# A change to a kernel

A Trainium2 kernel in raw Bass. Each change is traced through the code before it is run; then its result is given, and at the end why.

## The inputs

From the reference program:

~~~python
D_MODEL = 1024
BATCH = 1
SEQ = 512
DEPTH = 1
DEC_BATCH = 8
DEC_SEQ = 8
PAST_LEN = 4096
PAGE_SIZE = 128
ATT_HEADS = 4
ATT_HEAD_DIM = 64
ATT_V_DIM = 2 * ATT_HEAD_DIM
ATT_WIDTH = ATT_HEADS * ATT_V_DIM
SSD_HEADS = 8
SSD_HEAD_DIM = 64
SSD_WIDTH = SSD_HEADS * SSD_HEAD_DIM
SSD_GROUPS = 2
D_STATE = 128
CONV_W = 4
CONV_DIM = SSD_WIDTH + 2 * SSD_GROUPS * D_STATE
SSD_CHUNK = 128
MIX_WIDTH = ATT_WIDTH + SSD_WIDTH
IN_WIDTH = 3 * ATT_WIDTH + SSD_WIDTH + CONV_DIM + SSD_HEADS
SPLITS = [ATT_WIDTH, 2 * ATT_WIDTH, 3 * ATT_WIDTH, 3 * ATT_WIDTH + SSD_WIDTH,
          3 * ATT_WIDTH + SSD_WIDTH + CONV_DIM]
D_FF = 4 * D_MODEL
N_BUCKETS = 32
MAX_DISTANCE = 128
MAX_EXACT = N_BUCKETS // 2
Q_BLOCK = 128
EPS = 1e-6
kernel_name = "hymba_diffattn_ssd_decoder_step"
F32 = jnp.float32
~~~

The reference program's inputs, by name, type and shape:

~~~text
x_prompt: float32 [1, 512, 1024]
x_sample: float32 [8, 8, 1024]
cache_k: float32 [1, 320, 128, 4, 2, 64]
cache_v: float32 [1, 320, 128, 4, 128]
state_conv: float32 [1, 8, 3, 1024]
state_ssm: float32 [1, 8, 8, 64, 128]
page_table: int32 [8, 32]
c_prompt: float32 [1, 1024]
c_sample: float32 [8, 1024]
rel_bias: float32 [32, 4]
w_ada: float32 [1, 1024, 6144]
b_ada: float32 [1, 6144]
g_mix: float32 [1, 1024]
g_ffn: float32 [1, 1024]
w_in: float32 [1, 1024, 3080]
w_out: float32 [1, 1024, 1024]
lam_q1: float32 [1, 64]
lam_k1: float32 [1, 64]
lam_q2: float32 [1, 64]
lam_k2: float32 [1, 64]
subln_g: float32 [1, 128]
conv_w: float32 [1, 4, 1024]
conv_b: float32 [1, 1024]
dt_bias: float32 [1, 8]
a_log: float32 [1, 8]
d_skip: float32 [1, 8]
ssd_norm_g: float32 [1, 512]
w_up: float32 [1, 1024, 4096]
w_down: float32 [1, 4096, 1024]
g_final: float32 [1024]
~~~

## The kernel

This version passes the check below. Parts that the changes do not touch are left out, as marked.

~~~python
from contextlib import ExitStack
import concourse.bass as bass
from concourse import mybir
F32 = mybir.dt.float32
F32R = mybir.dt.float32r
I32 = mybir.dt.int32
ALU = mybir.AluOpType
ACT = mybir.ActivationFunctionType
AX = mybir.AxisListType.X
P = 128
D = 1024
KT = D // P
TP, NB, DT = 512, 8, 8
TS = NB * DT
T = TP + TS
HF = T // 2
MT = TP // P
PAGES, PAGE = 32, 128
H, HD, VD = 4, 64, 128
SH, SP_, NS, GR = 8, 64, 128, 2
CONV = SH * SP_ + 2 * GR * NS
XT_, BT_ = 4, 4
NF = 4 * D // P
# ... lines 24 to 28 left out
IP = 4
# ... lines 30 to 47 left out
def program(nc, a, o, scratch):
    ctx = ExitStack()
    with ctx:
        def sb(name, shape):
            return ctx.enter_context(nc.sbuf_tensor(name, shape, F32))
        sems = {}
        def S(name):
            if name not in sems:
                sems[name] = ctx.enter_context(nc.semaphore(name))
            return sems[name]
# ... lines 58 to 62 left out
        def twin(name, shape):
            with ExitStack() as place:
                rounded = place.enter_context(nc.sbuf_tensor(name + "_r", shape, F32R))
            return sb(name, shape), rounded
        ring, ring_r = twin("ring", [P, SLOTS * SLOT])
        xT, xT_r = twin("xT", [P, KT, T])
        hT, hT_r = twin("hT", [P, KT, T])
        mix, mix_r = twin("mix", [P, KT, T])
        cst = sb("cst", [P, K_N])
        cols = sb("cols", [P, NROW])
        mod = sb("mod", [P, 48, 9])
        g1 = sb("g1", [P, KT, 9])
        g2 = sb("g2", [P, KT, 9])
        rs = sb("rs", [P, T])
        cT = sb("cT", [P, KT, 9])
        small = sb("small", [P, 64])
        rows = sb("rows", [SH, 3, T])
        tok = sb("tok", [P, 5, 3, SH])
        dec = sb("dec", [P, SH, MT + NB])
        arena, arena_r = twin("arena", [P, 27230])
        def at(off, *shape, parts=P, of=arena):
            n = 1
            for s in shape:
                n *= s
            v = of[0:parts, off:off + n]
            if len(shape) == 2:
                v = v.rearrange("p (a b) -> p a b", b=shape[1])
            if len(shape) == 3:
                v = v.rearrange("p (a b c) -> p a b c", b=shape[1], c=shape[2])
            if len(shape) == 4:
                v = v.rearrange("p (a b c d) -> p a b c d", b=shape[1], c=shape[2], d=shape[3])
            return v
        def at_r(off, *shape):
# ... lines 96 to 136 left out
        hdec = sb("hdec", [P, 4, NB])
        NK = PAGES * PAGE
        DEC = 8448
        kts = at(DEC, 2, H, IP * PAGE)
        sc = at(DEC + 4096, NK + TS)
        pr = at(DEC + 8256, NK + TS)
        pT = at(DEC + 12416, 2, IP * P)
# ... lines 144 to 146 left out
        sel = g1[:, :, :].rearrange("p a b -> p (a b)")[:, 0:NB * H]
        xtok2 = at(8192, 5, D)
        UH = NF // 2
        u = at(0, UH, T)
        ul, uh = at_r(0, UH, T), at_r(UH * T, UH, T)
        hh_ffn = at_r(2 * UH * T, KT, T)
        wh_ffn = at_r(2 * UH * T + KT * T, 2, SLOT)
        hh_in, hl = xT_r, hT_r
        wh_in = [at_r(TMP + 2048, SLOT), at_r(TMP + 7640, SLOT)]
        wdth, wdtl = at_r(TMP + 11440, KT, SH), at_r(TMP + 9856, KT, SH)
        mh, ml = hT_r, mix_r
        odt = at(14000, 2, H * TS)
        ytok = at(0, 2, D)
        ident = cst[:, K_ID:K_ID + P]
        ones = cst[:, K_ONE:K_ONE + P]
        bk = [ctx.enter_context(nc.psum_tensor(f"bank{i}", [P, 512], F32)) for i in range(8)]
        n_in = 12
        N_ADA1, N_ADA2 = 8, 16
# ... lines 165 to 171 stand in the diff
        I_UP = I_OUT + 4
        N_FFN = 32
        ring_sem = [S(f"ring_loaded{k}") for k in range(SLOTS)]
        def landed(n):
            def upto(lo, hi, inc):
                hi = min(hi, n + 1)
                return sum(inc for m in range(lo, hi) if m % SLOTS == n % SLOTS) if hi > lo else 0
            return upto(0, I_DEC, 16) + upto(I_DEC, I_OUT, 16 * IP) + upto(I_OUT, I_UP + N_FFN + SLOTS, 16)
        def slot_r(n):
            return ring_r[:, (n % SLOTS) * SLOT:(n % SLOTS + 1) * SLOT]
        def slot(n):
            return ring[:, (n % SLOTS) * SLOT:(n % SLOTS + 1) * SLOT]
        def split(n):
# ... lines 185 to 198 left out
        def arrived(eng, n, i=0, step=0):
            per = landed(n + step) - landed(n) if step else 0
            eng.wait_ge(ring_sem[n % SLOTS], i * per + landed(n) if step else landed(n))
        def rows4(dram, r0, nk, c0, nc_):
            return dram[r0:r0 + nk * P, c0:c0 + nc_].rearrange("(k p) c -> p k c", p=P)
        def seg(v, s):
            return v[:, s:s + TP], v[:, 3 + TP:XPW].rearrange("p (b w) -> p b w", w=DT + 3)[:, :, s:s + DT]
        sfin = rs[:, 0:512].rearrange("p (t n) -> p t n", t=4)
        block = ctx.enter_context(nc.Block())
        @block.sync
        def _(sp):
            npar = [0]
            def par(dst, src):
                sp.dma_start(dst, src).then_inc(S("params_loaded"), 16)
                npar[0] += 1
            par(crow[0:1, :], a["c_prompt"])
            par(crow[1:9, :], a["c_sample"])
            par(cst[:, :], a["shape_consts"])
            par(newb[:, :, :].rearrange("p b k -> p (b k)"), a["shape_new"])
            par(picks, a["shape_picks"])
            for c0, n, src in ((C_BADA, 48, a["b_ada"][0]), (C_GMIX, 8, a["g_mix"][0]), (C_GFFN, 8, a["g_ffn"][0]),
                               (C_GFIN, 8, a["g_final"]), (C_CB, 8, a["conv_b"][0]), (C_SSD, 4, a["ssd_norm_g"][0]),
                               (C_SUB, 1, a["subln_g"][0])):
                par(vrow[c0:c0 + n, :], src.rearrange("(r c) -> r c", c=P))
            par(vrow[C_CW:C_CW + 32, :], a["conv_w"][0].rearrange("i (r c) -> (i r) c", c=P))
            for j, name in enumerate(("lam_q1", "lam_q2", "lam_k1", "lam_k2")):
                par(small[0:HD, j:j + 1], a[name].rearrange("a b -> b a"))
            for j, name in enumerate(("dt_bias", "a_log", "d_skip")):
                par(small[0:SH, 4 + j:5 + j], a[name].rearrange("a b -> b a"))
            par(small[0:32, 8:12], a["rel_bias"])
            par(scr[0:24, :], a["state_conv"][0].rearrange("b w c -> (b w) c"))
            par(hot[0:33, :, :], a["shape_hot"])
            par(rows[0:SH, 2, :], a["shape_starts"])
            assert npar[0] == N_PAR, npar
            for m in range(MT):
                sp.dma_start(xtok[:, m, :], a["x_prompt"][0, m * P:(m + 1) * P, :]).then_inc(S("x_loaded"), 16)
            sp.dma_start(xtok[0:TS, MT, :], a["x_sample"].rearrange("b t d -> (b t) d")).then_inc(S("x_loaded"), 16)
            def free(n, i=None, step=0):
                if i is not None:
                    sp.wait_ge(S("ring_used"), i * step + (n - SLOTS + 1))
                elif n >= SLOTS:
                    sp.wait_ge(S("ring_used"), n - SLOTS + 1)
            def load(n, src, nk=KT, i=None, step=0):
                free(n, i, step)
                sp.dma_start(slot(n).rearrange("p (k c) -> p k c", k=nk), src).then_inc(ring_sem[n % SLOTS], 16)
# ... lines 244 to 246 left out
            sp.dma_start(wdt[:, :, :], rows4(w_in, 0, KT, 3072, SH)).then_inc(S("wdt_loaded"), 16)
# ... lines 248 to 250 left out
            sp.wait_ge(S("setup_dve"), SETUP_DVE["tables_ready"])
            sp.dma_start(scratch.rearrange("r h t -> h r t"), brow[0:H, :, :]).then_inc(S("tables_stored"), 16)
            sp.wait_ge(S("tables_stored"), 16)
            sp.wait_ge(S("x_free"), 1)
            f0 = bass.AP(scratch.tensor, scratch.offset, [[1, P], [TAB, H], [1, 2 * P]])
            sp.dma_start(wrev, f0).then_inc(S("bias_loaded"), 16)
            sp.wait_ge(S("near_zero"), 1)
            for h in range(H):
                for j in range(2):
                    row = 32 * h + DT * j
                    sp.dma_start(nearr[row:row + DT, :],
                                 bass.AP(scratch.tensor, scratch.offset + h * TAB + OFF - (DT - 1),
                                         [[1, DT], [1, NBIAS]])).then_inc(S("bias_loaded"), 16)
            for n in range(SLOTS, n_in):
                load(I_IN + n, rows4(w_in, 0, KT, in_order[n] * IT, IT))
            with sp.Fori(0, N_ADA2 // SLOTS) as i:
                for k in range(SLOTS):
                    load(I_ADA2 + k, w_ada[:, bass.ds((i * SLOTS + (N_ADA1 + k)) * IT, IT)]
                         .rearrange("(k p) c -> p k c", p=P), i=i, step=SLOTS)
            kc, vc = a["cache_k"], a["cache_v"]
            pt = a["page_table"]
            numbers = {}
            def pages(n, what, b, i=None, step=0):
                g = int(what[1:])
                if g % 4 == 0:
                    _, numbers[what[0]] = nc.values_load_multi_w_load_instructions(
                        pt[bass.ds(b, 1), g * IP:(g + 4) * IP], engines=[mybir.EngineType.SP],
                        min_val=0, max_val=N_POOL - 1)
                phys = numbers[what[0]][g % 4 * IP:(g % 4 + 1) * IP]
                free(n, i, step)
                src = kc if what[0] == "K" else vc
                for p in range(IP):
                    sp.dma_start(slot(n)[:, p * 512:(p + 1) * 512],
                                 src[bass.ds(phys[p], 1), :, :].rearrange("a p f -> (a p) f"))\
                        .then_inc(ring_sem[n % SLOTS], 16)
            for g in range(8):
                pages(I_DEC + g, f"K{g}", 0)
            with sp.Fori(0, NB - 1) as i:
                for k, what in enumerate(BODY):
                    pages(I_LOOP + k, what, i + 1 if what[0] == "K" else i, i=i, step=16)
            for g in range(8):
                pages(I_LAST + g, f"V{g}", NB - 1)
            for k in range(4):
                load(I_OUT + k, rows4(a["w_out"][0], 0, KT, k * IT, IT))
            for ph in range(2):
                up, down = I_UP + 16 * ph, I_UP + 16 * ph + 8
                with sp.Fori(0, 2) as i:
                    for k in range(4):
                        load(up + k, a["w_up"][0][:, bass.ds((i * 4 + (8 * ph + k)) * IT, IT)]
                             .rearrange("(k p) c -> p k c", p=P), i=i, step=4)
                with sp.Fori(0, 2) as i:
                    for k in range(4):
                        r0 = (2 * ph + k % 2) * D
                        load(down + k, a["w_down"][0][r0:r0 + D, bass.ds((i * 2 + k // 2) * IT, IT)]
                             .rearrange("(k p) c -> p k c", p=P), i=i, step=4)
            for m in range(5):
                sp.wait_ge(S("yt_a"), m + 1)
                sp.wait_ge(S("yt_v"), m + 1)
                n = P if m < MT else TS
                dst = o["y_p"][m * P:(m + 1) * P, :] if m < MT else o["y_s"]
                sp.dma_start(dst, ytok[0:n, m % 2, :]).then_inc(S(f"y_stored{m % 2}"), 16)
            for k, stores in enumerate((3, 2)):
                sp.wait_ge(S(f"y_stored{k}"), 16 * stores)
                sp.wait_ge(S(f"kout_stored{k}"), 16 * stores)
            sp.wait_ge(S("out_stored"), 16 * 8)
        tiles = [("x", c) for c in range(8)] + [("d", 0)] + [("z", t) for t in range(4)]
        tiles += [("q", h) for h in range(4)] + [("k", h) for h in range(4)]
        tiles += [("v", 5 * half + m) for half in range(2) for m in range(5)]
        by_dve = [sum(1 for kind, _ in tiles[:n] if kind not in "v") for n in range(len(tiles) + 1)]
        first = {"x": 0, "z": 4, "q": 6, "k": 8, "v": 10}
        tile_sign, plain = [], 0
        for kind, t in tiles:
            if (kind == "v" and t % 5 == 4) or (kind in "qkzx" and t % 2 == 1):
                tile_sign.append(("ring_used", I_IN + first[kind] + (t // 5 if kind == "v" else t // 2) + 1))
# ... lines 325 to 328 left out
        def _(pool):
# ... lines 330 to 362 left out
            with pool.Fori(0, NB - 1) as i:
                pool.wait_ge(S("s_ps"), i * 8 + 8)
                pool.wait_ge(S("q_ready"), i + 1)
                pool.tensor_copy(qcur[:, :, 0:2 * DT],
                                 qbd[:, bass.ds(i + 1, 1), :, :, :].rearrange("p a h j t -> p (a h) (j t)"))\
# ... lines 368 to 374 left out
        def _(pe):
            mm, tr = pe.matmul, pe.transpose
            def turn_x(k, src):
                pe.wait_ge(S("x_reloaded" if k else "x_loaded"), 16 * 5)
                for m in range(5):
                    n = P if m < MT else TS
                    for half in range(2):
                        w = 2 * m + half
                        if w >= 4:
                            pe.wait_ge(S("xt_a" if half == 0 else "xt_v"), 5 * k + (w - 4) // 2 + 1)
                        for f in range(4):
                            ins = tr(bk[w % 4][:, f * P:f * P + n],
                                     src[0:n, m, (4 * half + f) * P:(4 * half + f + 1) * P], ident[0:n, 0:n])
                        ins.then_inc(S("xt_ps"), 1)
            pe.wait_ge(S("params_loaded"), 16 * N_PAR)
# ... lines 390 to 414 left out
            def norm_sum(k):
                for f in range(KT):
                    pe.wait_ge(S("squares"), KT * k + f + 1)
                    mm(bk[6][:, 0:HF], ones, hT[:, f, 0:HF], start=(f == 0), stop=(f == KT - 1))
                    ins = mm(bk[7][:, 0:HF], ones, hT[:, f, HF:T], start=(f == 0), stop=(f == KT - 1))
# ... lines 420 to 427 left out
            def ada(n0, i):
# ... lines 429 to 433 left out
                for q in range(2):
                    pe.wait_ge(S("ada_sb"), i * 2 + (q + 3))
                    for t in range(4):
                        ins = mm(bk[3][:, bass.ds(i * (8 * 9) + (4 * q + t) * 9, 9)], adas[:, q, t * P:(t + 1) * P],
# ... lines 438 to 443 left out
            def dense(bp, bs, w, c0, m, fs, hi, lo, start=True, stop=True):
                for j, f in enumerate(fs):
                    for k, (a_, b_) in enumerate(((w[0], hi), (w[0], lo), (w[1], hi))):
                        s = start and j == 0 and k == 0
                        e = stop and j == len(fs) - 1 and k == 2
                        mm(bp[0:m, 0:HF], a_[:, j, c0:c0 + m], b_[:, f, 0:HF], start=s, stop=e)
                        ins = mm(bs[0:m, 0:HF], a_[:, j, c0:c0 + m], b_[:, f, HF:T], start=s, stop=e)
                return ins
            def tok_rows():
                pe.wait_ge(S("rows_ready"), 1)
                for m in range(5):
                    n = P if m < MT else TS
                    for r in range(3):
                        ins = tr(bk[6][0:n, (3 * m + r) * SH:(3 * m + r + 1) * SH], rows[0:SH, r, m * P:m * P + n],
# ... lines 458 to 469 left out
            for n, (kind, t) in enumerate(tiles):
                bp, bs = bk[2 * (n % 2)], bk[2 * (n % 2) + 1]
# ... lines 472 to 476 left out
                if kind == "v":
                    half, m = t // 5, t % 5
                    k = I_IN + first["v"] + half
                    r = P if m < MT else TS
                    w = parts(pe, k)
                    for f in range(KT):
                        for j, (x, w_) in enumerate(((hh_in, w[0]), (hh_in, w[1]), (hl, w[0]))):
                            ins = mm(bp[0:r, 0:IT], x[:, f, m * P:m * P + r], w_[:, f, :],
                                     start=(f == 0 and j == 0), stop=(f == KT - 1 and j == 2))
                elif kind == "d":
                    pe.wait_ge(S("wdt_low"), 1)
                    ins = dense(bp, bs, (wdth, wdtl), 0, SH, range(KT), hh_in, hl)
                else:
                    k = I_IN + first[kind] + t // 2
                    w = parts(pe, k)
                    if n == 0:
                        for f in range(KT):
                            pe.wait_ge(S("h_low"), f + 1)
                            ins = dense(bp, bs, [x[:, f:f + 1, :] for x in w], 0, P, (f,), hh_in, hl,
                                        f == 0, f == KT - 1)
                    else:
                        ins = dense(bp, bs, w, (t % 2) * P, P, range(KT), hh_in, hl)
# ... lines 499 to 596 left out
            def bcast(h):
# ... lines 598 to 600 left out
                mm(bk[h % 2][:, :], sel, rows[0:SH, 1, 0:TP], start=True, stop=True)
                mm(bk[2 + h % 2][:, 0:TS], sel, rows[0:SH, 1, TP:T], start=True, stop=True).then_inc(S("cs_bc"), 1)
# ... lines 603 to 640 left out
            for g in range(GR):
                for t in (2 * g, 2 * g + 1):
                    pe.wait_ge(S("ssd_sq"), t + 1)
                    mm(bk[2 * g][:, 0:HF], ones, hT[:, t, 0:HF], start=(t % 2 == 0), stop=(t % 2 == 1))
                    ins = mm(bk[2 * g + 1][:, 0:HF], ones, hT[:, t, HF:T], start=(t % 2 == 0), stop=(t % 2 == 1))
                ins.then_inc(S("ssd_ss"), 1)
            pe.wait_ge(S("bblk_ready"), 1)
            for t in range(4):
                for q in range(2):
                    x = 2 * t + q
                    if x >= 2:
                        pe.wait_ge(S("ssm_sb"), x - 1)
                    mm(bk[4 + q][:, :], xws[:, t * P:(t + 1) * P],
                       bblk[0:TS, t // 2, 4 * q:4 * q + 4, :].rearrange("p b n -> p (b n)"),
# ... lines 655 to 661 stand in the diff
                for p in range(IP):
                    if i is not None or g or p >= 2:
                        pe.wait_ge(S("kt_sb"), items * IP + (p - 1))
# ... lines 665 to 670 stand in the diff
                    pe.wait_ge(S("s_sb"), items - 1)
                pe.wait_ge(S("kt_sb"), items * IP + IP)
                for h in range(H):
                    ins = mm(bk[2 + g % 2][32 * h:32 * h + 32, :], qcur[:, h, :], kts[:, g % 2, h, :],
                             start=True, stop=True)
                ins.then_inc(S("s_ps"), 1)
            def new_scores():
                for h in range(H):
                    ins = mm(bk[7][32 * h:32 * h + 32, 0:TS], qcur[:, h, :], kT[:, h, TP:T], start=True, stop=True)
# ... lines 680 to 686 stand in the diff
                for p in range(IP):
                    for h in range(H):
# ... lines 689 to 698 stand in the diff
                                 vtk[0:TS, MT, h * VD:(h + 1) * VD], start=False, stop=True)
                    ins.then_inc(S("o_ps"), 1)
            def turn_p(g, exps):
                if g % 2 == 0 and g < 8:
                    pe.wait_ge(S("exp_done"), exps + (g // 2 + 1))
                bank = bk[4 + 2 * (g % 2)]
                if g < 8:
                    for p in range(IP):
                        ins = tr(bank[:, p * P:(p + 1) * P], pr[:, (IP * g + p) * P:(IP * g + p + 1) * P], ident)
                else:
                    ins = tr(bank[0:TS, 0:P], pr[:, NK:NK + TS], ident)
                ins.then_inc(S("pt_ps"), 1)
            def combine(i, new):
                pe.wait_ge(S("on_ready"), i + 1)
# ... lines 713 to 737 stand in the diff
            turn_x(1, xtok2)
            pe.wait_ge(S("mix_ready"), 2)
            pe.wait_ge(S("xt_a"), 10)
            pe.wait_ge(S("xt_v"), 10)
            for k in range(4):
                w = parts(pe, I_OUT + k)
                for t in range(2):
                    x = 2 * k + t
                    if x >= 2:
                        pe.wait_ge(S("op_sb"), x - 1)
                    bp, bs = bk[2 * (x % 2)], bk[2 * (x % 2) + 1]
                    dense(bp, bs, w, t * P, P, range(KT), mh, ml)\
                        .then_inc(S("op_ps" if t == 0 else "ring_used"), 1)
            norm_sum(1)
            pe.wait_ge(S("h_low"), 2 * KT)
            for ph in range(2):
                up, down = I_UP + 16 * ph, I_UP + 16 * ph + 8
                with pe.Fori(0, 2) as i:
                    for k in range(4):
                        w = parts(pe, up + k, i, 4)
                        for t in range(2):
                            x = 2 * k + t
                            pe.wait_ge(S("up_sb"), i * 8 + (UH * ph + x + 1))
# ... lines 761 to 771 stand in the diff
                            bp, bs = bk[4 * c + 2 * t], bk[4 * c + 2 * t + 1]
                            ins = dense(bp, bs, w, t * P, P, range(8 * kk, 8 * kk + 8), uh, ul, kk == 0, kk == 1)
                            if t == 1:
                                ins.then_inc(S("ring_used"), 1)
                            elif kk == 1:
                                ins.then_inc(S("down_ps"), 1)
            norm_sum(2)
            pe.wait_ge(S("h_prompt"), 3 * KT)
            for m in range(5):
                n = P if m < MT else TS
                for half in range(2):
                    w = 2 * m + half
                    if w >= 4:
                        pe.wait_ge(S("yt_a" if half == 0 else "yt_v"), (w - 4) // 2 + 1)
                    for k in range(4):
                        ins = tr(bk[w % 4][0:n, k * P:(k + 1) * P], hT[:, 4 * half + k, m * P:m * P + n], ident)
                    ins.then_inc(S("yt_ps"), 1)
        @block.scalar
        def _(act):
            step = Tally(S("act_step"))
            def A(out, in_, f, **kw):
                return act.activation(out, in_, f, **kw)
            act.wait_ge(S("params_loaded"), 16 * N_PAR)
# ... lines 795 to 808 left out
            def norm(k):
# ... lines 810 to 812 left out
                link(act, A(rs[:, 0:HF], bk[6][:, 0:HF], ACT.Ln, scale=1.0 / D, bias=cst_eps), step)
                link(act, A(rs[:, HF:T], bk[7][:, 0:HF], ACT.Ln, scale=1.0 / D, bias=cst_eps), step)
# ... lines 815 to 841 left out
            for n, (kind, t) in enumerate(tiles):
                bp = bk[2 * (n % 2)]
                sign, count = tile_sign[n]
                act.wait_ge(S(sign), count)
                if kind == "q":
                    ins = A(qT[:, t, 0:HF], bp[:, 0:HF], ACT.Copy, scale=HD ** -0.5)
                elif kind == "k":
                    ins = A(kT[:, t, 0:HF], bp[:, 0:HF], ACT.Copy)
                elif kind == "v":
                    half, m = t // 5, t % 5
                    r = P if m < MT else TS
                    ins = A(vtk[0:r, m, half * IT:(half + 1) * IT], bp[0:r, 0:IT], ACT.Copy)
                elif kind == "d":
                    ins = A(rs[0:SH, 0:HF], bp[0:SH, 0:HF], ACT.Identity, bias=small[0:SH, 4:5])
                elif kind == "z":
                    ins = A(zT[:, t, 0:HF], bp[:, 0:HF], ACT.Copy)
                else:
                    ins = A(xp[:, t, 3:3 + HF], bp[:, 0:HF], ACT.Copy)
# ... lines 860 to 876 left out
                if n == 10:
                    act.wait_ge(S("dt_abs"), 1)
                    link(act, A(rows[0:SH, 0, :], rows[0:SH, 0, :], ACT.Exp, scale=-1.0), step)
                    A(rows[0:SH, 0, :], rows[0:SH, 0, :], ACT.Ln, bias=1.0).then_inc(S("dt_ln"), 1)
                if n == 11:
                    act.wait_ge(S("dt_gap"), 1)
                    A(rows[0:SH, 2, :], rows[0:SH, 2, :], ACT.Exp).then_inc(S("dt_w"), 1)
# ... lines 884 to 942 left out
            for g in range(GR):
                act.wait_ge(S("ssd_ss"), g + 1)
                r = hT[:, 4 + g, :]
                link(act, A(r[:, 0:HF], bk[2 * g][:, 0:HF], ACT.Ln, scale=1.0 / 256, bias=cst_eps), step)
                link(act, A(r[:, HF:T], bk[2 * g + 1][:, 0:HF], ACT.Ln, scale=1.0 / 256, bias=cst_eps), step)
# ... lines 948 to 951 left out
            def copy_page(page, i=None):
                if page % IP < IP - 1:
                    n = page // IP * (IP - 1) + page % IP + 1
                    act.wait_ge(S("kt_ps"), n if i is None else i * (8 * (IP - 1)) + (8 * (IP - 1) + n))
                elif i is None:
                    act.wait_ge(S("ring_used"), I_DEC + page // IP + 1)
                else:
                    act.wait_ge(S("ring_used"), i * 16 + (I_LOOP + BODY.index(f"K{page // IP}") + 1))
                g, p = page // IP, page % IP
                if i is not None or g >= 2:
                    act.wait_ge(S("s_ps"), g - 1 if i is None else i * 8 + (g + 7))
# ... lines 963 to 969 left out
            for page in range(PAGES):
                copy_page(page)
                if page % IP == IP - 1:
                    f = page // IP
                    A(mh[:, f, 0:TP if f < H else T], mix[:, f, 0:TP if f < H else T], ACT.Copy)\
                        .then_inc(S("m_high"), 1)
            with act.Fori(0, NB - 1) as i:
                for page in range(PAGES):
# ... lines 978 to 992 left out
            for k in range(4):
                split_high(act, I_OUT + 2 + k)
            act.wait_ge(S("x_ready"), X_READY["x1_ready"])
            norm(1)
            modulate(1, g2, 24)
            high_parts(1, hh_ffn)
            def up_tile(ph, x, i):
                n = I_UP + 16 * ph + x // 2
                if x % 2 == 0:
                    act.wait_ge(S("up_ps"), i * 4 + (8 * ph + x // 2 + 1))
                else:
                    act.wait_ge(S("ring_used"), i * 4 + (n + 1))
                tile = u[:, bass.ds(i * 8 + x, 1), :].rearrange("p a t -> p (a t)")
                htile = uh[:, bass.ds(i * 8 + x, 1), :].rearrange("p a t -> p (a t)")
                for half in range(2):
                    ins = A(tile[:, half * HF:(half + 1) * HF], bk[2 * (x % 2) + half][:, 0:HF], ACT.Relu)
                    if half == 0:
                        ins.then_inc(S("relu_half"), 1)
                ins.then_inc(S("up_sb"), 1)
                act.wait_ge(S("relu_half"), i * 8 + (UH * ph + x + 1))
                act.wait_ge(S("up_sb"), i * 8 + (UH * ph + x + 3))
                A(htile, tile, ACT.Square).then_inc(S("u_high"), 1)
            for k in range(2):
                A(small[:, 56:57], cst_eps, ACT.Copy).then_inc(S("up_sb"), 1)
                act.wait_ge(S("up_sb"), k + 1)
            for ph in range(2):
                up, down = I_UP + 16 * ph, I_UP + 16 * ph + 8
                with act.Fori(0, 2) as i:
                    for k in range(4):
                        up_tile(ph, 2 * k, i)
                        up_tile(ph, 2 * k + 1, i)
                        split_high(act, up + k + 2, i, 4)
                if ph == 0:
# ... lines 1026 to 1044 left out
        def _(v):
# ... lines 1046 to 1054 left out
            v.wait_ge(S("params_loaded"), 16 * N_PAR)
# ... lines 1056 to 1159 left out
            dt, cs, dw = (rows[0:SH, r, :] for r in range(3))
            raw = dA = rs[0:SH, :]
            v.wait_ge(S("qbd_zero"), 1)
            for n, (kind, t) in enumerate(tiles):
# ... lines 1164 to 1192 left out
                if kind == "v":
# ... lines 1194 to 1196 left out
                bs = bk[2 * (n % 2) + 1]
                sign, count = tile_sign[n]
                v.wait_ge(S(sign), count)
                sv = bs[:, TP - HF:HF].rearrange("p (b t) -> p b t", b=NB)
                if kind == "q":
                    step.up(v.tensor_scalar(qT[:, t, HF:TP], bs[:, 0:TP - HF], HD ** -0.5, None, ALU.mult))
                    L(v.tensor_scalar(qbd[0:64, :, t, 0, :], sv[0:64], HD ** -0.5, None, ALU.mult))
                    ins = v.tensor_scalar(qbd[64:128, :, t, 1, :], sv[64:128], HD ** -0.5, None, ALU.mult)
                elif kind == "k":
                    ins = v.tensor_copy(kT[:, t, HF:T], bs[:, 0:HF])
                elif kind == "d":
                    ins = v.tensor_scalar(rs[0:SH, HF:T], bs[0:SH, 0:HF], small[0:SH, 4:5], None, ALU.add)
                elif kind == "z":
                    ins = v.tensor_copy(zT[:, t, HF:T], bs[:, 0:HF])
                else:
                    step.up(v.tensor_copy(xp[:, t, 3 + HF:3 + TP], bs[:, 0:TP - HF]))
# ... lines 1213 to 1353 left out
            for r in range(2):
                half = slice(64 * r, 64 * r + 64)
                L(v.tensor_copy(hdec[half, :, :], dec[half, r:SH:2, MT:MT + NB]))
# ... lines 1357 to 1390 left out
            def take_new(b, n):
                v.wait_ge(S("new_ps"), n + 1)
                link(v, v.tensor_tensor(sc[:, NK:NK + TS], bk[7][:, 0:TS],
                                        newb[:, bass.ds(b, 1), :].rearrange("p a c -> p (a c)"), ALU.add), chain)
# ... lines 1395 to 1399 left out
            def copy_p(groups, g):
                v.wait_ge(S("pt_ps"), groups + (g + 1))
                bank = bk[4 + 2 * (g % 2)]
                if g < 8:
                    ins = v.tensor_copy(pT[:, g % 2, :], bank[:, :])
                else:
                    ins = v.tensor_copy(pT[0:TS, 0, 0:P], bank[0:TS, 0:P])
                ins.then_inc(S("pt_sb"), 1)
# ... lines 1408 to 1413 left out
                v.tensor_scalar(on, bk[5][:, 0:P], small[:, 55:56], None, ALU.mult).then_inc(S("on_ready"), 1)
            def take_out(i):
                v.wait_ge(S("od_ps"), i + 1)
                v.tensor_copy(mix[:, 0:H, bass.ds(TP + i * DT, DT)],
                              bk[7][:, P:P + NB * H].rearrange("p (h t) -> p h t", h=H)).then_inc(S("od_sb"), 1)
            for g in range(8):
                v.wait_ge(S("m_high"), g + 1)
                end = TP if g < H else T
                step.up(v.tensor_tensor(ml[:, g, 0:end], mix[:, g, 0:end], mh[:, g, 0:end], ALU.subtract))
                take_scores(g, 0)
                if g == 3:
                    take_new(0, 0)
            largest(0)
# ... lines 1427 to 1448 stand in the diff
                largest(i + 1)
                take_out(i)
            chain.n = base + per * (NB - 1)
            inverse(NB - 1)
            for g in range(9):
                copy_p(9 * (NB - 1), g)
            finish(NB - 1)
            v.wait_ge(S("od_ps"), NB)
            v.tensor_copy(mix[:, 0:H, T - DT:T], bk[7][:, P:P + NB * H].rearrange("p (h t) -> p h t", h=H))\
                .then_inc(S("od_sb"), 1)
            v.wait_ge(S("od_sb"), NB + 1)
            v.memset(small[:, 61:62], 0.0).then_inc(S("od_ready"), 1)
# ... lines 1461 to 1474 left out
            for x in range(KT):
# ... lines 1476 to 1479 left out
                bp, bs = bk[2 * (x % 2)], bk[2 * (x % 2) + 1]
                ga = mod[:, 16 + x, :]
                xs = xT[:, x, TP:T].rearrange("p (b t) -> p b t", b=NB)
                step.up(v.scalar_tensor_tensor(xT[:, x, 0:HF], bp[:, 0:HF], ga[:, 0:1], xT[:, x, 0:HF], ALU.mult, ALU.add))
                step.up(v.scalar_tensor_tensor(xT[:, x, HF:TP], bs[:, 0:TP - HF], ga[:, 0:1], xT[:, x, HF:TP],
                                               ALU.mult, ALU.add))
                g8 = rs[:, 0:TS].rearrange("p (b t) -> p b t", b=NB)
                L(v.tensor_tensor(g8, bs[:, TP - HF:HF].rearrange("p (b t) -> p b t", b=NB),
# ... lines 1488 to 1496 left out
            for k in range(4):
                v.memset(small[:, 61:62], 0.0).then_inc(S("down_sb"), 1)
                v.wait_ge(S("down_sb"), k + 1)
            square = Tally(S("square"))
            down_step = Tally(S("down_step"))
            def up_low(ph, x, i):
                v.wait_ge(S("u_high"), i * 8 + (UH * ph + x + 1))
                tile = u[:, bass.ds(i * 8 + x, 1), :].rearrange("p a t -> p (a t)")
                htile = uh[:, bass.ds(i * 8 + x, 1), :].rearrange("p a t -> p (a t)")
                ltile = ul[:, bass.ds(i * 8 + x, 1), :].rearrange("p a t -> p (a t)")
                square.n = i * 8 + (UH * ph + x)
                link(v, v.tensor_tensor(tile, tile, tile, ALU.mult), square)
                v.tensor_tensor(ltile, tile, htile, ALU.subtract).then_inc(S("u_ready"), 1)
            def down_tiles(ph, c, i):
                down = I_UP + 16 * ph + 8
                for t in range(2):
                    if t == 0:
                        v.wait_ge(S("down_ps"), i * 2 + (4 * ph + c + 1))
                    else:
                        v.wait_ge(S("ring_used"), i * 4 + (down + 2 * c + 2))
                    down_step.n = i * 12 + (24 * ph + 6 * c + 3 * t)
                    bp, bs = bk[4 * c + 2 * t], bk[4 * c + 2 * t + 1]
                    tile = xT[:, bass.ds(i * 4 + (2 * c + t), 1), :].rearrange("p a t -> p (a t)")
                    ga = mod[:, bass.ds(i * 4 + (40 + 2 * c + t), 1), :].rearrange("p a c -> p (a c)")
                    down_step.up(v.scalar_tensor_tensor(tile[:, 0:HF], bp[:, 0:HF], ga[:, 0:1], tile[:, 0:HF],
                                                        ALU.mult, ALU.add))
                    down_step.up(v.scalar_tensor_tensor(tile[:, HF:TP], bs[:, 0:TP - HF], ga[:, 0:1], tile[:, HF:TP],
                                                        ALU.mult, ALU.add))
                    g8 = rs[:, t * TS:(t + 1) * TS].rearrange("p (b t) -> p b t", b=NB)
                    link(v, v.tensor_tensor(g8, bs[:, TP - HF:HF].rearrange("p (b t) -> p b t", b=NB),
                                            bc(ga[:, 1:9].unsqueeze(2), [P, NB, DT]), ALU.mult), down_step)
                    xs = tile[:, TP:T].rearrange("p (b t) -> p b t", b=NB)
                    v.tensor_tensor(xs, xs, g8, ALU.add).then_inc(S("down_sb"), 1)
            for ph in range(2):
                up, down = I_UP + 16 * ph, I_UP + 16 * ph + 8
                with v.Fori(0, 2) as i:
                    for k in range(4):
                        up_low(ph, 2 * k, i)
                        up_low(ph, 2 * k + 1, i)
                        split_low(v, up + k + 2, i, 4)
                if ph == 0:
                    with v.Fori(0, 2) as i:
                        for k in range(4):
                            split_low(v, down + k + 2, i, 4)
                            if k % 2 == 1:
                                down_tiles(ph, k // 2, i)
                    v.wait_ge(S("down_sb"), KT + 4)
                else:
                    for i in range(2):
                        for k in range(4):
                            if 4 * i + k < 6:
                                split_low(v, down + 4 * i + k + 2)
                            if k % 2 == 1:
                                down_tiles(ph, k // 2, i)
            v.wait_ge(S("down_sb"), 2 * KT + 4)
            v.memset(small[:, 61:62], 0.0).then_inc(S("x_ready"), 1)
            norm(2)
            for m in range(5):
                n = P if m < MT else TS
                v.wait_ge(S("yt_ps"), 2 * m + 2)
                if m >= 2:
                    v.wait_ge(S(f"y_stored{m % 2}"), 16 * (m // 2))
                v.tensor_copy(ytok[0:n, m % 2, TP:D], bk[(2 * m + 1) % 4][0:n, :]).then_inc(S("yt_v"), 1)
N_PAR = 24
N_POOL = 320
def shape_constants():
    import numpy as np
    c = np.zeros((P, K_N), np.float32)
    c[:, K_ID:K_ID + P] = np.eye(P)
    c[:, K_ONE:K_ONE + P] = 1
    s, l = np.meshgrid(np.arange(P), np.arange(P), indexing="ij")
    c[:, K_NM:K_NM + P] = np.where(s <= l, 0, BIG)
    s, l = s[:TS, :TS], l[:TS, :TS]
    c[:TS, K_NMS:K_NMS + TS] = np.where((s <= l) & (s // DT == l // DT), 0, BIG)
    c[:TS, K_BLK:K_BLK + NB] = np.arange(TS)[:, None] // DT == np.arange(NB)
    q = np.arange(NB * H)
    row = 32 * (q // DT) + q % DT
    for r in range(4):
        c[32 * r + np.arange(9), K_SUM + np.arange(9)] = 1
    picks = np.zeros((P, 2, NB * H), np.float32)
# ... lines 1577 to 1601 left out
def kernel(**inputs):
# ... lines 1603 to 1606 left out
    arrays = {k: _np.ascontiguousarray(v) for k, v in inputs.items()}
# ... lines 1608 to 1610 left out
    arrays = {f"in_{k}": v for k, v in arrays.items()}
    a = {k[3:]: nc.dram_tensor(k, v.shape, mybir.dt.from_np(v.dtype), kind="ExternalInput").ap()
         for k, v in arrays.items()}
    o = {k: nc.dram_tensor(f"out_{k}", s, F32, kind="ExternalOutput").ap() for k, s in _OUTS}
    scratch = nc.dram_tensor("bias_tables", (2, H, TAB), F32, kind="Internal").ap()
# ... lines 1616 to 1618 left out
~~~

## The check

Each version is built for the chip and then run in the instruction-level simulator with its race detector on. The run must end, and the outputs must be finite and agree with the reference within bounds. A version can fail by a data race, a semaphore race, a deadlock, NaN or inf, wrong values, a read of memory that it has not written, or a refusal by the build. The simulator fills memory that was never written with NaN and refuses most reads of bytes that still belong to an earlier tile. The race detector takes semaphore waits and drains, with what follows from them, as order. Queue order serves between TensorE's matmuls and transposes, except in the row-tile case below; on another engine it does not order a compute instruction's write after an earlier compute instruction's read, whatever the distance. It also counts as data races, when nothing orders them, two engines on one PSUM bank and 32-partition quadrant, reads included; two matmuls from different row tiles of one tiling mode into one bank and quadrant; and two Pool instructions in which different Q7 cores both read or both write the same 16 partitions, the cores being counted from each operand's start partition. A wait on an engine's compute instruction covers its earlier compute instructions. Most reads of SBUF or PSUM bytes last written under another tensor's name are refused, padding included.

## Change 1, to the kernel above

~~~diff
--- before.py
+++ after.py
@@ -165,7 +165,9 @@
         I_IN = N_ADA1
         I_ADA2 = I_IN + n_in
         I_DEC = I_ADA2 + N_ADA2
-        BODY = ["K0", "K1", "V0", "K2", "V1", "K3", "V2", "K4", "V3", "K5", "V4", "K6", "V5", "V6", "V7", "K7"]
+        BODY = ["K0", "K1", "V0", "K2", "V1", "K3", "V2", "K4", "V3", "K5", "V4", "K6", "V5", "V6", "K7", "V7"]
+        STEPS = ["T0", "T1", "S0", "P0", "V0", "P1", "S1", "T2", "V1", "P2", "S2", "T3", "V2", "P3", "S3", "T4", "V3",
+                 "P4", "S4", "T5", "V4", "P5", "S5", "T6", "V5", "P6", "S6", "V6", "P7", "P8", "T7", "V7", "S7"]
         I_LOOP = I_DEC + 8
         I_LAST = I_LOOP + 16 * (NB - 1)
         I_OUT = I_LAST + 8
@@ -655,7 +657,7 @@
                        start=True, stop=True).then_inc(S("ssm_ps"), 1)
             pe.wait_ge(S("dec_start"), 1)
             pe.wait_ge(S("dec_start_a"), 1)
-            def k_item(n, b, g, i=None, step=0):
+            def turn_k(n, g, i=None, step=0):
                 arrived(pe, n, i, step) if step else arrived(pe, n)
                 src = slot(n).rearrange("p (q c) -> p q c", q=IP)
                 items = g if i is None else i * 8 + (8 + g)
@@ -665,6 +667,8 @@
                     for h in range(H):
                         ins = tr(bk[p % 2][:, h * P:(h + 1) * P], src[:, p, h * P:(h + 1) * P], ident)
                     ins.then_inc(S("kt_ps" if p < IP - 1 else "ring_used"), 1)
+            def score(g, i=None):
+                items = g if i is None else i * 8 + (8 + g)
                 if g == 0:
                     pe.wait_ge(S("q_ready"), 1 if i is None else i + 2)
                 if i is not None or g >= 2:
@@ -680,7 +684,6 @@
                 ins.then_inc(S("new_ps"), 1)
             def v_item(n, g, it, i=None, step=0):
                 groups = (9 * it if i is None else i * 9) + g
-                exps = 4 * it if i is None else i * 4
                 arrived(pe, n, i, step) if step else arrived(pe, n)
                 src = slot(n).rearrange("p (q c) -> p q c", q=IP)
                 pe.wait_ge(S("pt_sb"), groups + (2 if g == 7 else 1))
@@ -689,10 +692,6 @@
                         ins = mm(bk[5][32 * h:32 * h + 16, 0:P], pT[:, g % 2, p * P + 32 * h:p * P + 32 * h + 16],
                                  src[:, p, h * P:(h + 1) * P], start=(g == 0 and p == 0), stop=False)
                 ins.then_inc(S("ring_used"), 1)
-                if g < 7:
-                    turn_p(g + 1, exps)
-                if g == 6:
-                    turn_p(8, exps)
                 if g == 7:
                     for h in range(H):
                         ins = mm(bk[5][32 * h:32 * h + 16, 0:P], pT[0:TS, 0, 32 * h:32 * h + 16],
@@ -713,25 +712,32 @@
                 pe.wait_ge(S("new_sb"), new)
                 mm(bk[7][:, P:P + NB * H], on, sel, start=True, stop=True).then_inc(S("od_ps"), 1)
             for g in range(8):
-                k_item(I_DEC + g, 0, g)
-                if g == 3:
+                turn_k(I_DEC + g, g)
+                if g >= 1:
+                    score(g - 1)
+                if g == 4:
                     new_scores()
+            score(7)
             with pe.Fori(0, NB - 1) as i:
-                for k, what in enumerate(BODY):
-                    g = int(what[1:])
-                    if what[0] == "K":
-                        k_item(I_LOOP + k, i + 1, g, i=i, step=16)
-                    else:
-                        v_item(I_LOOP + k, g, None, i=i, step=16)
-                    if what == "K1":
-                        turn_p(0, i * 4)
-                    if what == "K3":
+                for what in STEPS:
+                    kind, g = what[0], int(what[1:])
+                    if kind == "T":
+                        turn_k(I_LOOP + BODY.index(f"K{g}"), g, i=i, step=16)
+                    if kind == "S":
+                        score(g, i)
+                    if kind == "P":
+                        turn_p(g, i * 4)
+                    if kind == "V":
+                        v_item(I_LOOP + BODY.index(f"V{g}"), g, None, i=i, step=16)
+                    if what == "S3":
                         pe.wait_ge(S("od_sb"), i + 1)
                         new_scores()
                 combine(i, i + 2)
-            turn_p(0, 4 * (NB - 1))
-            for g in range(8):
-                v_item(I_LAST + g, g, NB - 1)
+            for what in STEPS:
+                if what[0] == "P":
+                    turn_p(int(what[1:]), 4 * (NB - 1))
+                if what[0] == "V":
+                    v_item(I_LAST + int(what[1:]), int(what[1:]), NB - 1)
             combine(NB - 1, NB)
             pe.wait_ge(S("od_sq"), 1)
             mm(bk[4][:, 0:H * TS], ones, odt[:, 0, :], start=True, stop=True).then_inc(S("od_ss"), 1)
@@ -761,11 +767,11 @@
                             bp, bs = bk[2 * (x % 2)], bk[2 * (x % 2) + 1]
                             dense(bp, bs, w, t * P, P, range(KT), hh_ffn, hl)\
                                 .then_inc(S("up_ps" if t == 0 else "ring_used"), 1)
-                pe.wait_ge(S("u_ready"), UH * (ph + 1))
                 with pe.Fori(0, 2) as i:
                     for k in range(4):
                         w = parts(pe, down + k, i, 4)
                         c, kk = k // 2, k % 2
+                        pe.wait_ge(S("u_ready"), UH * ph + 8 * (kk + 1))
                         for t in range(2):
                             if kk == 0:
                                 pe.wait_ge(S("down_sb"), i * 4 + (KT * ph + 2 * c + t + 1))
@@ -1427,22 +1433,18 @@
             v.memset(small[:, 61:62], 0.0).then_inc(S("od_sb"), 1)
             v.wait_ge(S("od_sb"), 1)
             base = chain.n
-            per = sum((2 if w == "K7" else 1) if w[0] == "K" else 0 for w in BODY) + 1 + 1 + 2
+            per = 9 + 1 + 1 + 2
             with v.Fori(0, NB - 1) as i:
                 chain.n = i * per + base
-                for what in BODY:
-                    g = int(what[1:])
-                    if what == "K0":
+                for what in STEPS:
+                    kind, g = what[0], int(what[1:])
+                    if what == "S0":
                         inverse(i)
-                    if what[0] == "K":
+                    if kind == "S":
                         take_scores(g, i * 8 + 8)
-                    elif g < 7:
-                        copy_p(i * 9, g + 1)
-                    if what == "K1":
-                        copy_p(i * 9, 0)
-                    if what == "V6":
-                        copy_p(i * 9, 8)
-                    if what == "K3":
+                    if kind == "P":
+                        copy_p(i * 9, g)
+                    if what == "S3":
                         take_new(i + 1, i + 1)
                     if what == "V7":
                         finish(i)
~~~

### Trace

1. Hunks in order.
   - BODY swaps V7 and K7 at the end, and STEPS is new (T, S, P, V).
   - `k_item` splits into `turn_k` (banks 0/1, `kt_ps`, `ring_used`) and `score` (banks 2/3, `kts`, `s_sb`, `s_ps`).
   - `v_item` loses its `turn_p` calls and `exps` (banks 4/6, `pt_ps`, `pT`).
   - PE's prefix, loop and last batch follow STEPS, and the prefix `new_scores` (bank 7) moves to g == 4.
   - FFN: the `u_ready` wait, `UH * (ph + 1)` before the down loop, becomes `UH * ph + 8 * (kk + 1)` inside it.
   - Vector: `per` is rewritten and its loop follows STEPS.

2. Does PE use ring slots in SP's order? The T and V entries of STEPS read T0 T1 V0 T2 V1 T3 V2 T4 V3 T5 V4 T6 V5 V6 T7 V7. The new BODY is K0 K1 V0 K2 V1 K3 V2 K4 V3 K5 V4 K6 V5 V6 K7 V7, the same order. `ring_used` rises once in each, and `copy_page` takes its count from `BODY.index`, so K7 moves from place 15 to 14 on every engine.

3. `kts` has two halves. The Scalar copy of K(g) in the loop waits `s_ps >= i * 8 + (g + 7)`, which is S(g-2). `turn_k` at p = 2 waits for a copy of its own item, so S(g-2) must precede T(g) on PE.
   - Start of a trip: T0 needs the previous S6 and T1 the previous S7, both issued.
   - Middle: T3 follows S1.
   - End: T7 follows S6.
   - Prefix: T2 follows `score(0)`.
   No cycle appears. Before S(g) reads, `kt_sb >= items * IP + IP` covers all four pages.

4. Banks 2/3: S(g) waits `s_sb >= items - 1`. At i = 0, g = 2 that is 9: eight prefix reads plus the read of S0, the last user of bank 2. Banks 0/1: at g = 1, p = 0 the wait is `kt_sb >= 3`, so page 2 of K0 has left bank 0. Both hold.

5. Banks 4/6 and `pT` without the nested `turn_p`: P2 writes bank 4, last read by `copy_p` 0. V0 waited `pt_sb >= 1`, and it precedes P2. P7 follows V5, and P8 follows V6, whose wait is `pt_sb >= i*9 + 7`, copy 6. In the other direction, copy 8 overwrites `pT` half 0 read by V6. It waits for P8's `pt_ps`, and P8 is after V6 on the in-order TensorE. V7 waits for `i*9 + 9`, copies 7 and 8. The next P0 follows V7. The last batch gives P0 V0 P1 V1 … V6 P7 P8 V7, the former sequence.

6. Could P wait for an exp that waits back? Lines 978 to 992 are left out. Before P0, P2, P4 and P6 the same T items have been issued as before (through T1, T2, T4, T6). S1 is now later than P0, but Scalar's printed need for S1 is the copy of K3, which needs T3 anyway. No printed line forms a cycle.

7. Vector chain: the old `per` was 7 + 2 + 4 = 13, and the new one is 9 + 4 = 13. `finish` still comes before `take_scores(7)`, and `inverse` before `take_scores(0)`. Pool rewrites `qcur` after `s_ps >= i*8 + 8`, which follows S7 and the earlier `new_scores`. For bank 7, the prefix `take_new` follows `take_scores(3)` and PE issues it after S3. In the loop `od_sb >= i + 1` guards it.

8. FFN: is the data of u complete for each down step? kk = 0 reads tiles 0 to 7 and waits for UH*ph + 8. kk = 1 reads tiles 8 to 15 and waits for UH*ph + 16. With UH = 16 the operands are covered.

9. What else did the removed wait for 16 order? The up phase writes `bk[2 * (x % 2)]` and the next bank: x = 6 in banks 0/1, x = 7 in banks 2/3. The down phase writes `bk[4 * c + 2 * t]`; for c = 0 that is banks 0/1 and then 2/3. Scalar reads the up banks in `A(tile[...], bk[2 * (x % 2) + half][:, 0:HF], ACT.Relu)`. Before, `u_ready` 16 came after Vector's work on tile 15, which waits for `u_high`, which follows the Relus.

10. Which waits remain before the first down matmul, ph = 0, i = 0, k = 0, t = 0?
    - `u_ready >= 8`: tiles 0 to 7 only.
    - `down_sb >= 1`: met by the four memsets at the start of Vector's section.
    - the last `up_sb` wait by PE, i = 1, x = 7: 8 + 7 + 1 = 16. Two increments are extra, so it covers 14 tiles, 0 to 13.
    - `parts(pe, down + 0)`: its body is left out. Its producers are printed: `split_high(act, up + k + 2, i, 4)` at i = 1, k = 2 handles up + 8 = down + 0, issued after tiles 12 and 13 and before `up_tile` for 14 and 15. Vector's `split_low` stands likewise after `up_low` of tile 13.
    So the weights can be ready with tiles 14 and 15 still in banks 0 to 3.

11. By time: PE finishes x = 6 and x = 7, signals, and goes on. Scalar must still take tile 14 from banks 0/1 (two Relus, two waits, a Square), then tile 15. PE's down matmul with start=True goes to bank 0 at once. Nothing orders that write after Scalar's Relu of tile 14. The next, t = 1, has only `down_sb >= 2` and writes banks 2/3 against tile 15. The Trainium skill (PSUM page) says that a TensorE write and a ScalarE read on one bank and quadrant collide unless guarded by a semaphore. Step 8 covered the operands and not the banks.

12. Could down + 1's split close it? Its `split_high` follows tile 15, but PE needs it only at k = 1, after k = 0 has written banks 0 to 3. Phase ph = 1 has the same gap.

13. Weighing: the attention reordering holds on its printed lines. The down projection's first writes to banks 0 to 3 are unordered with Scalar's reads of up tiles 14 and 15. The race detector should report this whatever the timing, ahead of any comparison of values. The forecast is a PSUM data race.

Verdict before the run: it fails with a data race (chance of passing: 5 in 100).

### Result

The version failed with a data race.

~~~text
PsumBankConflict: PSUM bank conflict (core 0): PE WRITE(bank0) and the earlier Activation READ(bank0) both use PSUM bank 0, partitions 0-31, and nothing orders them: the earlier instruction is Activation instruction #644 and engine PE is only synchronized with Activation instructions through #643.
Prior Instruction I-9029 : ACT Activation out=[dt.float32@arena_set:R[Activation_tmp_9027][[27230, 128], [1, 288]]] in=[dt.float32@bank0_set:[[512, 128], [1, 288]], 0, 1, 0] func=ActivationFunctionType.Relu  update:S[relu_half]++1
Current Instruction I-6575 :  PE Matmult wait:S[down_sb]>=R[PE_tmp_6572] out=[dt.float32@bank0_set:[[512, 128], [1, 288]]] in=[dt.float32r@arena_r_set+9216:[[27230, 128], [1, 288]], dt.float32r@arena_r_set+23040:[[27230, 128], [1, 128]]] start_tensor_calc=True stop_tensor_calc=False tile_size=(128, 128) tile_position=(0, 0) 
~~~

## Trying a fix

Steps 9 to 11 found it: I-6575 is the first down matmul with c = 0, t = 0, and I-9029, Activation #644, is a Relu of the up tile in bank0. PE is synchronized only through #643. PE must wait for both last tiles' reads, in both phases.

~~~diff
--- before.py
+++ after.py
@@ -768,4 +768,5 @@
                             dense(bp, bs, w, t * P, P, range(KT), hh_ffn, hl)\
                                 .then_inc(S("up_ps" if t == 0 else "ring_used"), 1)
+                pe.wait_ge(S("up_sb"), UH * (ph + 1) + 2)
                 with pe.Fori(0, 2) as i:
                     for k in range(4):
~~~

Scalar raises up_sb twice at the start and once per tile, so 18 and 34 cover tile 15's second Relu and everything before it. Only Scalar's activations raise `up_sb`, and its increments up to 18 and 34 need PE signals issued before the wait and SP's weight loads, which wait only for such `ring_used` signals, so the count cannot race or block. The u_ready waits per half stay. The remaining risk is a later fault that this one hid, in phase 1 or the down loop; the printed waits there show none. Chance of passing: 90 in 100.

The patched version passed the check.

The passing run confirms that waiting for `up_sb` at 18 and 34 removes the conflict in both phases, with the attention order and the `u_ready` split kept. It cures the fault. The first down tile, in banks 0/1, needs only tile 14's reads, at 17 and 33, so it gives up an overlap with tile 15's Relus. The patched version was not run on a chip.

## Why change 1 failed

The deciding rule is the check's, and the Trainium skill's PSUM page has it too: two engines on one bank and quadrant need a semaphore between them. Before the change, `pe.wait_ge(S("u_ready"), UH * (ph + 1))` supplied it, since each `up_low` result follows `u_high` and so Scalar's Relus. A chip would be harmed if they overlap: the page measures error 1004 and wrong reads; the matmul may also overwrite unread results.

The trace in hindsight. The forecast was right, and by the true cause. Steps 9 to 11 decided it, and their counts hold: `up_sb` 16 minus 2 is 14 tiles, and i = 1, k = 2 splits up + 8. Step 10 leaned on the left-out body of `parts`, and the message agrees with its reading. Step 1 was wrong to say that PE's prefix follows STEPS: the prefix keeps its own loop, with `turn_k` for item g ahead of `score(g - 1)` and `score(7)` after the loop. Step 3 reads that order rightly, so nothing turned on the slip. Step 6 rested on left-out Scalar lines. The failing run reached the down projection with no earlier report. The patched version leaves the attention order untouched and passed, so the conclusion of steps 2 to 7, that the reordering holds, is now borne out by the whole check, values included. The ph = 1 gap of step 12 is closed by the same line, at 34, though no run showed that gap by itself.

To carry over. When a matmul's wait for a whole phase is loosened to the operands it reads, check whether the old wait also ordered another engine's last accesses, reads or writes, to the PSUM banks that the matmul writes.
